# A change to a kernel

A Trainium2 kernel in Tile. Each change is traced through the code before it is run; then its result is given, and at the end why.

## The inputs

From the reference program:

~~~python
D_MODEL = 2048
BATCH = 1
SEQ = 512
DEPTH = 1
CTX_LEN = 256
GRID_W = 64
N_DIR = 2
D_MIX = D_MODEL
SSD_WIDTH = D_MIX // 2
GDN_WIDTH = D_MIX - SSD_WIDTH
SSD_HEAD_DIM = 64
SSD_HEADS = SSD_WIDTH // SSD_HEAD_DIM
SSD_GROUPS = 2
SSD_HEADS_PER_GROUP = SSD_HEADS // SSD_GROUPS
SSD_STATE = 128
SSD_CONV_DIM = SSD_WIDTH + 2 * SSD_GROUPS * SSD_STATE
GDN_HEAD_DIM = 128
GDN_HEADS = GDN_WIDTH // GDN_HEAD_DIM
GDN_CONV_DIM = 3 * GDN_WIDTH
CONV_K = 5
CHUNK = 128
EPS = 1e-6
OFF_XBC = D_MIX
OFF_DT = OFF_XBC + SSD_CONV_DIM
OFF_QKV = OFF_DT + N_DIR * SSD_HEADS
OFF_BETA = OFF_QKV + GDN_CONV_DIM
OFF_ALPHA = OFF_BETA + N_DIR * GDN_HEADS
IN_DIM = OFF_ALPHA + N_DIR * GDN_HEADS
DEPTH_2 = 2
PLE_DIM = 256
N_EVEN = (DEPTH_2 + 1) // 2
N_ODD = DEPTH_2 // 2
CHUNK_2 = 64
CONV_W = 4
A_DK = 128
A_WIDTH = D_MODEL // 2
A_HEADS = A_WIDTH // A_DK
A_DV = A_WIDTH // A_HEADS
A_QK = A_HEADS * A_DK
B_WIDTH = D_MODEL // 2
B_BLOCK = 128
B_BLOCKS = B_WIDTH // B_BLOCK
LRU_C = 8.0
def setup_inputs(seed=0):
    out = dict(first_inputs(seed))
    for name, value in second_inputs(seed + 1).items():
        if name != "x":
            out[name + "_2"] = value
    return out
def setup_inputs(seed=0):
    import zlib
    import numpy as np
    out = dict(_drawn_inputs(seed))
    spreads = {}
    factors = {'ctx': 3.457,
     'c_ctx': 4.806,
     'b_ada': 4.068,
     'post_norm_w': 3.183,
     'conv_ssd_b': 6.318,
     'ssd_d': 4.496,
     'ssd_norm_w': 3.596,
     'gdn_norm_w': 6.105,
     'e_norm_2': 4.794,
     'a_lb_logits_2': 8.0,
     'a_norm_2': 8.0,
     'b_conv_b_2': 3.45,
     'b_b_r_2': 8.0,
     'b_b_i_2': 5.551,
     'o_norm_2': 6.565,
     'c_conv_b_2': 200.0,
     'c_b_i_2': 64.0,
     'c_norm_2': 30.631,
     'ple_norm_2': 39.088,
     'final_norm_2': 20.534}
    for name, (base, spread) in spreads.items():
        noise = np.random.default_rng([zlib.crc32(name.encode()), seed]).standard_normal(out[name].shape)
        drawn = base * np.exp(spread * noise) if base else spread * noise
        out[name] = jnp.asarray(drawn.astype(out[name].dtype))
    for name, factor in factors.items():
        out[name] = (out[name] * factor).astype(out[name].dtype)
    return out
~~~

## The kernel

This version passes the check below. Parts that the changes do not touch are left out, as marked.

~~~python
import numpy as np
import concourse.bass as bass
import concourse.tile as tile
from concourse import mybir
from concourse.masks import make_identity
F32 = mybir.dt.float32
F32R = mybir.dt.float32r
AF = mybir.ActivationFunctionType
ALU = mybir.AluOpType
PSUM = bass.MemoryType.PSUM
DRAM = bass.MemoryType.DRAM
P = 128
EPS = 1e-6
FEED = dict(f0=20, q1=12, q2=8, q3=9, q4=9, ks=7, vn=7, sc=7, qk=8, so=4)
MUL, ADD, SUB, MAX, MIN = ALU.mult, ALU.add, ALU.subtract, ALU.max, ALU.min
# ... lines 16 to 61 left out
    sc = np.zeros((96, 4), f32)
# ... lines 63 to 110 left out
class Prog:
# ... lines 112 to 117 left out
    def consts(self):
# ... lines 119 to 130 left out
        for m, s in ((self.mU, 1), (self.mL, -1)):
            nc.gpsimd.memset(m, 1.0)
            nc.gpsimd.affine_select(out=m, in_=m, pattern=[[s, P]], compare_op=ALU.is_ge,
                                    fill=0.0, base=0, channel_multiplier=-s)
# ... lines 135 to 137 left out
    def gemm_steps(self, blocks, kc=16):
        nc, wp = self.nc, self.wp
# ... lines 140 to 144 left out
        for q in (self.order if kc == 16 else range(kc // qk)):
            sp = []
            for b in blocks:
                m = b["src"].shape[2]
                with self.tc.high_priority():
                    r = wp.tile([P, qk, m], F32, tag="wr", name="wr", bufs=self.wr_bufs)
                    nc.sync.dma_start(r, b["src"][:, q * qk:(q + 1) * qk, :])
                    hi = wp.tile([P, qk, m], F32R, tag="wh", name="wh", bufs=self.w_bufs)
                    lo = wp.tile([P, qk, m], F32R, tag="wl", name="wl", bufs=self.w_bufs)
                    nc.scalar.activation(out=hi, in_=r, func=AF.Copy)
                    nc.vector.tensor_tensor(out=lo, in0=r, in1=hi.bitcast(F32), op=SUB)
# ... lines 156 to 173 left out
    def gemm_tokens(self, src, done):
        nc, wp = self.nc, self.wp
        n = src.shape[2]
        ps = [self.pm.tile([P, 512], F32, tag="mm", name="mm") for _ in range(4)]
        ks = [4 * q + k for q in self.order for k in range(4)]
        for k0 in range(0, 16, 512 // n):
            kn = ks[k0:k0 + 512 // n]
            with self.tc.high_priority():
# ... lines 182 to 184 left out
                nc.scalar.activation(out=hi, in_=r, func=AF.Copy)
                nc.vector.tensor_tensor(out=lo, in0=r, in1=hi.bitcast(F32), op=SUB)
# ... lines 187 to 211 left out
        ps = self.pm.tile([P, 512], F32, tag="mm", name="mm")
        return dict(src=src, acts=[(hi, lo, ps[:m, :], id(ps))], done=done)
    def sc(self, name="sc"):
        return self.pq.tile([P, 512], F32, tag="sc", name=name)
    def split(self, raw, hi, lo, scale=None):
        nc = self.nc
        if scale is None:
            nc.scalar.activation(out=hi, in_=raw, func=AF.Copy)
            nc.vector.tensor_tensor(out=lo, in0=raw, in1=hi.bitcast(F32), op=SUB)
        else:
            nc.scalar.activation(out=hi, in_=raw, func=AF.Identity, scale=scale)
            nc.vector.scalar_tensor_tensor(out=lo, in0=raw, scalar=scale, in1=hi.bitcast(F32),
                                           op0=MUL, op1=SUB)
    def rsqrt_rows(self, acc, n, out, tmp):
        nc = self.nc
        N = acc.shape[-1]
        ps = self.sc("rs")
        nc.tensor.matmul(ps[:, :N], self.ones, acc, start=True, stop=True)
        v, tmp = tmp[0][:, :N], tmp[1][:, :N]
        nc.vector.tensor_scalar(out=v, in0=ps[:, :N], scalar1=1.0 / n, scalar2=EPS, op0=MUL, op1=ADD)
        self.tc.keep_in_program_order(nc.scalar.preload_act_table_set("natural_log_exp_and_others"))
        nc.scalar.activation(out=tmp, in_=v, func=AF.Ln)
        nc.scalar.activation(out=out, in_=tmp, func=AF.Exp, scale=-0.5)
        nc.scalar.activation(out=tmp, in_=out, func=AF.Square)
        nc.vector.scalar_tensor_tensor(out=tmp, in0=v, scalar=-0.5, in1=tmp, op0=MUL, op1=MUL)
        nc.vector.scalar_tensor_tensor(out=out, in0=tmp, scalar=1.5, in1=out, op0=ADD, op1=MUL)
    def transposes(self, ps, dst, srcs):
        nc = self.nc
        o = 0
        for s in srcs:
            a, b = s.shape
            nc.tensor.transpose(ps[:b, o:o + a], s, self.ident[:a, :a])
            o += a
    def startup(self):
        nc, D = self.nc, self.D
        self.xh, self.xl, self.ch, self.cl = [], [], [], []
        with self.tc.tile_pool(name="st", bufs=2, side="right") as st:
# ... lines 249 to 256 left out
            c4 = st.tile([P, 16, 4], F32R, name="c4", bufs=1)
            nc.scalar.activation(out=c4[:, :, 0:2], in_=cc, func=AF.Copy)
            nc.vector.tensor_tensor(out=c4[:, :, 2:4], in0=cc, in1=c4[:, :, 0:2].bitcast(F32), op=SUB)
# ... lines 260 to 262 left out
            def modulation(k):
                pr = self.sc("pr")
                for q in range(8):
# ... lines 266 to 269 left out
                    nc.scalar.activation(out=wh, in_=w, func=AF.Copy)
                    (nc.gpsimd if q % 4 == 3 else nc.vector).tensor_tensor(out=wl, in0=w, in1=wh.bitcast(F32), op=SUB)
                    for j in range(2):
                        for i, x in enumerate((wl, wh)):
                            nc.tensor.matmul(pr[0:4, 0:256], c4[:, 2 * q + j, :], x[:, j, :],
                                             start=(q + j + i == 0), stop=(q + j + i == 9))
                row = st.tile([4, 256], F32, name="row")
                nc.scalar.activation(out=row, in_=pr[0:4, 0:256], func=AF.Copy)
# ... lines 278 to 315 left out
            for s in (slice(256, 768), slice(0, 256)):
                tmp = [st.tile([P, 768], F32, name="sq")[:, 0:512] for i in range(2)]
                self.rsqrt_rows(acc[:, s], 2048, R[:, s], tmp)
# ... lines 319 to 341 left out
    def conv5(self, ps, is_lat, taps, bias, out, th):
# ... lines 343 to 351 left out
        nc.scalar.activation(out=pad[:, :, 2:n + 2], in_=pv, func=AF.Copy)
# ... lines 353 to 363 left out
        ps = self.pm.tile([P, 512], F32, tag="mm", name="mm")
        if share is None:
            pc, o = self.pm.tile([P, 512], F32, tag="mm", name="mmc"), 0
# ... lines 367 to 386 left out
    def small_done(self, ps, pc):
        nc, b1 = self.nc, self.b1
        with self.tc.tile_pool(name="sm", bufs=1, side="right") as st:
# ... lines 390 to 414 left out
            totb = tot.unsqueeze(2).to_broadcast([96, 6, P])
            v3 = lambda q: q.rearrange("p (c n) -> p c n", c=6)
            nc.vector.tensor_tensor(out=v3(x), in0=totb, in1=v3(a), op=SUB)
# ... lines 418 to 422 left out
            nc.vector.tensor_tensor(out=v3(de), in0=totb, in1=v3(a), op=SUB)
# ... lines 424 to 438 left out
            for src, s1, s2, g0 in ((a, self.AAs, self.AAg, 64), (sp, self.dts, self.beg, 32),
                                    (de, self.DEs, self.DEg, 64), (ea, self.EAs, self.EAg, 64)):
                for c0, c1 in ((0, 4), (4, 6)):
# ... lines 442 to 446 left out
                    nc.scalar.activation(out=s1[:, c0:c1], in_=qv[:, :, 0:32], func=AF.Copy)
                    nc.scalar.activation(out=s2[:, c0:c1], in_=qv[:, :, g0:g0 + 16], func=AF.Copy)
# ... lines 449 to 466 left out
    def to_tm(self, dst, lat, ctx, eng="act"):
        nc = self.nc
        for src, c0, n in ((ctx, 0, 2), (lat, 2, 4)):
# ... lines 470 to 472 left out
            nc.scalar.activation(out=dst[:, c0:c0 + n, :], in_=qv, func=AF.Copy)
    def ssd_cb(self):
# ... lines 475 to 482 left out
        for o, m in ((self.cbU, self.mU), (self.cbL, self.mL)):
            nc.vector.tensor_tensor(out=o, in0=qv, in1=m.unsqueeze(1).to_broadcast([P, 4, P]), op=MUL)
    def ssd_unit(self, u, xt):
        nc, sp = self.nc, self.sp
        h0 = 4 * u
        bc = lambda ap: ap.unsqueeze(2).to_broadcast([P, 4, 64])
# ... lines 489 to 492 left out
        for d in (1, 0):
# ... lines 494 to 496 left out
            for i, c in enumerate(order):
# ... lines 498 to 506 left out
                if i < 5:
# ... lines 508 to 513 left out
                    if H is None:
                        nc.scalar.activation(out=Hn, in_=ps[:, 0:256], func=AF.Copy)
# ... lines 516 to 520 left out
        for b in range(2):
# ... lines 522 to 524 left out
            nc.scalar.activation(out=o, in_=q, func=AF.Copy)
            nc.sync.dma_start(self.yr[2 * u + b], o)
    def ssd_diag(self, u, c, xt, y, yo, e, drow):
# ... lines 528 to 536 left out
        for r in range(4):
            f, b = h0 + r, 16 + h0 + r
            nc.vector.tensor_scalar(out=Rf[:, r], in0=Rf[:, r], scalar1=self.AAs[:, c, f:f + 1],
                                    scalar2=None, op0=SUB)
            nc.scalar.activation(out=Z[:, r], in_=self.cbL[:, c - 2], func=AF.Copy, scale=self.dts[:, c, b:b + 1])
            nc.vector.scalar_tensor_tensor(out=Rf[:, r], in0=Rb[:, r], scalar=self.AAs[:, c, b:b + 1],
                                           in1=Rf[:, r], op0=SUB, op1=MIN)
# ... lines 544 to 558 left out
    def gdn_prep(self, h):
# ... lines 560 to 569 left out
        for c in range(6):
            s = slice(c * P, (c + 1) * P)
            nc.gpsimd.tensor_scalar(out=E[:, s], in0=E[:, s], scalar1=self.AAg[:, c, h:h + 1],
                                    scalar2=None, op0=SUB)
            nc.vector.scalar_tensor_tensor(out=E[:, s], in0=Rb[:, s], scalar=self.AAg[:, c, 8 + h:9 + h],
                                           in1=E[:, s], op0=SUB, op1=MIN)
# ... lines 576 to 580 left out
        for c0, n in ((0, 4), (4, 2)):
            q = self.sc("kT")
            self.transposes(q, None, [kf[:, (c0 + i) * P:(c0 + i + 1) * P] for i in range(n)])
            nc.scalar.activation(out=kt[:, c0:c0 + n], in_=v6(q[:, :n * P]), func=AF.Copy)
# ... lines 585 to 597 left out
        for c0, n in ((0, 4), (4, 2)):
            q = self.sc("vT")
            self.transposes(q, None, [vf[:, (c0 + i) * P:(c0 + i + 1) * P] for i in range(n)])
            nc.vector.tensor_tensor(out=vt[:, c0:c0 + n], in0=v6(q[:, :n * P]),
                                    in1=ss[:, c0:c0 + n].unsqueeze(2).to_broadcast([P, n, P]), op=MUL)
# ... lines 603 to 614 left out
        for b in range(4):
            r = slice(32 * b, 32 * b + 32)
            nc.scalar.activation(out=Xc[r], in_=Xv[r, :, r], func=AF.Copy)
        xs = []
        for d in range(2):
            x = g.tile([P, 6, 32], F32, name=f"Xs{d}", bufs=1)
            nc.vector.tensor_tensor(out=x, in0=Xc, in1=self.Dg[:, h, d].unsqueeze(2).to_broadcast([P, 6, 32]),
# ... lines 622 to 627 left out
    def gdn_solve(self, h, g, eng):
# ... lines 629 to 636 left out
        for j in range(31):
            a, b = 31 - j, j + 1
            o = t[:, :a * b].rearrange("p (a b) -> p a b", b=b)
            eng.tensor_tensor(out=o, in0=T[:, j + 1:, j:j + 1].to_broadcast([n, a, b]),
                              in1=T[:, j:j + 1, 0:b].to_broadcast([n, a, b]), op=MUL)
            eng.tensor_tensor(out=T[:, j + 1:, 0:b], in0=T[:, j + 1:, 0:b], in1=o, op=SUB)
        nc.gpsimd.affine_select(out=T, in_=T, pattern=[[1, 32], [-1, 32]], compare_op=ALU.is_gt, fill=0.0,
                                base=0, channel_multiplier=0)
# ... lines 645 to 735 left out
    def gdn_load(self, h):
# ... lines 737 to 754 left out
        for b in range(4):
            nc.scalar.activation(out=W[0][R[b], :, R[b]], in_=(WB if b == 2 else WF)[R[b]], func=AF.Copy)
            nc.scalar.activation(out=W[1][R[b], :, R[b]], in_=WB[R[b]], func=AF.Copy)
        r1 = g.tile([P, 6, 32], F32, name="r1")
        r2 = g.tile([P, 6, 32], F32, name="r2")
        for b in range(4):
            nc.gpsimd.tensor_tensor(out=self.X32[R[b], :, R[b ^ 1]], in0=X[R[b], :, R[b ^ 1]],
                                    in1=D[b & 1][R[b]].unsqueeze(2).to_broadcast([32, 6, 32]), op=MUL)
        for a in range(2):
            nc.gpsimd.tensor_tensor(out=self.X64[H[a], :, H[1 - a]], in0=X[H[a], :, H[1 - a]],
                                    in1=D[a][H[a]].unsqueeze(2).to_broadcast([64, 6, 64]), op=MUL)
# ... lines 766 to 770 left out
        nc.scalar.activation(out=t1[R[0], :, 0:32], in_=ZF[R[0]], func=AF.Copy)
        nc.scalar.activation(out=t1[R[1], :, 32:64], in_=ZF[R[1]], func=AF.Copy)
        nc.scalar.activation(out=t1[R[2], :, 0:32], in_=ZB[R[2]], func=AF.Copy)
        nc.scalar.activation(out=t1[R[3], :, 32:64], in_=ZB[R[3]], func=AF.Copy)
        return dict(kf=kf, kt=kt, vt=vt, W=W, WF=WF, r1=r1, r2=r2)
    def gdn_merge(self, hd):
# ... lines 777 to 788 left out
        for b in range(4):
            nc.scalar.activation(out=self.X32[R[b], :, R[b ^ 1]], in_=q1[R[b]], func=AF.Copy)
        self.feed(FEED["q1"])
        fb = prod(32, W[0], qc)
        nc.scalar.activation(out=W[0][R[2], :, R[2]], in_=WF[R[2]], func=AF.Copy)
# ... lines 794 to 801 left out
        for a in range(2):
            nc.scalar.activation(out=self.X64[H[a], :, H[1 - a]], in_=q3[H[a]], func=AF.Copy)
        t2 = g.tile([P, 6, 64], F32, name="t2")
        nc.scalar.activation(out=t2[H[0]], in_=W[1][H[0], :, H[0]], func=AF.Copy)
        nc.scalar.activation(out=t2[H[1]], in_=W[0][H[1], :, H[1]], func=AF.Copy)
# ... lines 807 to 811 left out
    def load(self, pool, name, shape, src, bufs=1):
# ... lines 813 to 815 left out
    def gdn_step(self, h, hd, cs, S, last=False):
# ... lines 817 to 831 left out
        for d, c in enumerate(cs):
# ... lines 833 to 838 left out
            if c >= 2:
                vns[d] = g.tile([P, P], F32, name="vn", bufs=2)
                nc.scalar.activation(out=vns[d], in_=q[:, 0:P], func=AF.Copy, scale=self.Dg[:, h, d, c:c + 1])
# ... lines 842 to 845 left out
        for d, c in enumerate(cs):
# ... lines 847 to 849 left out
            if S[d] is None:
                nc.scalar.activation(out=Sn[d], in_=q[:, 0:P], func=AF.Copy)
# ... lines 852 to 861 left out
    def gdn_lat(self, h, hd, qf):
# ... lines 863 to 870 left out
        for y, m in ((g.tile([P, 512], F32, name="Yf"), self.mU), (E, self.mL)):
            nc.gpsimd.tensor_tensor(out=y.rearrange("p (c n) -> p c n", n=P), in0=E.rearrange("p (c n) -> p c n", n=P),
                                    in1=m.unsqueeze(1).to_broadcast([P, 4, P]), op=MUL)
# ... lines 874 to 892 left out
        for i in range(4):
            cs = 2 + i, 5 - i
            vn, Sn = self.gdn_step(h, hd, cs, S, last=(i == 3))
            for d, c in enumerate(cs):
# ... lines 897 to 899 left out
                if i < 2:
                    nc.scalar.activation(out=o[:, c - 2], in_=q[:, 0:P], func=AF.Copy)
# ... lines 902 to 1064 left out
    def merge(self):
# ... lines 1066 to 1069 left out
        with tc.tile_pool(name="mp", bufs=1, side="right") as g:
# ... lines 1071 to 1085 left out
            def done(m, ps):
                mg[m] = g.tile([P, 512], F32, name="mg", bufs=16)
                nc.scalar.activation(out=mg[m], in_=ps, func=AF.Copy)
# ... lines 1089 to 1093 left out
                nc.sync.dma_start(t, D["xT"][4 * q:4 * q + 4].rearrange("k p n -> p k n"))
                xr += [t[:, k] for k in range(4)]
            self.stage(D["w_out"], 16, done)
            self.rsqrt_rows(acc, 2048, acc, self.sqtmp(g))
            self.nple = 8
            a2 = self.R
            self.acts()
            for k in range(16):
                nc.vector.scalar_tensor_tensor(out=mg[k], in0=mg[k], scalar=gp[:, k:k + 1], in1=acc, op0=MUL, op1=MUL)
                nc.vector.tensor_tensor(out=mg[k], in0=mg[k], in1=xr[k], op=ADD)
                nc.sync.dma_start(self.h1D[k], mg[k])
                self.act(k, mg[k], self.v("e_norm", k))
                self.squares(g, k, mg[k], a2, nc.gpsimd)
                if k == 3:
                    for m in range(self.nple):
                        self.ple(0, m, g)
            self.norm_rows(a2, self.sqtmp(g))
    def ple_in(self, g, n):
        self.ph, self.pl = [], []
        for k in range(2 * n):
            r = self.load(g, "pr", [P, 512], self.D["pT"][k // 2, k % 2])
            hi = g.tile([P, 512], F32R, name="phi", bufs=2 * n)
            lo = g.tile([P, 512], F32R, name="plo", bufs=2 * n)
            self.split(r, hi, lo)
            self.ph.append(hi)
            self.pl.append(lo)
    def ple(self, i, m, g):
        nc = self.nc
        acc = self.pacc[i]
        def done(ps):
            t = g.tile([P, 512], F32, name="plt", bufs=2)
            nc.scalar.activation(out=t, in_=ps, func=AF.Copy)
            nc.sync.dma_start(self.plD[i][m], t)
            self.squares(g, m, t, acc, nc.gpsimd, "psq")
        self.gemm([dict(src=self.D["plew"][i, m], done=done,
                        acts=[(h, l, ps, id(ps)) for h, l, ps in
                              [(self.ph[2 * i:], self.pl[2 * i:], self.sc("pl"))]])], kc=2)
        if m == 15:
            self.rsqrt_rows(acc, 2048, self.rpl[i], self.sqtmp(g))
    def norm_rows(self, acc, tmp):
        nc = self.nc
        self.rsqrt_rows(acc, 2048, self.R, tmp)
        nc.vector.tensor_scalar(out=self.Rh, in0=self.R, scalar1=0.5, scalar2=None, op0=MUL)
    def columns(self, Rc):
        q = self.sc("Rc")
        for c in range(4):
            self.nc.tensor.matmul(q[:, c:c + 1], self.R[:, c * P:(c + 1) * P], self.ident[:, 0:1], start=True, stop=True)
        self.nc.vector.tensor_copy(Rc, q[:, 0:4])
    def scaled(self, pool, ps, rows, tag, bufs=2):
        t = pool.tile([P, 512], F32, tag=tag, name=tag, bufs=bufs)
        self.nc.vector.tensor_tensor(out=t, in0=ps, in1=rows, op=MUL)
        return t
    def silu_rows(self, pool, ps, tag, bufs=2, out=None):
        nc = self.nc
        zh = self.scaled(pool, ps, self.Rh, "zh")
        o = out if out is not None else pool.tile([P, 512], F32, tag=tag, name=tag, bufs=bufs)
        nc.scalar.activation(out=o, in_=zh, func=AF.Tanh)
        nc.vector.scalar_tensor_tensor(out=o, in0=o, scalar=1.0, in1=zh, op0=ADD, op1=MUL)
        return o
    def conv4(self, ps, taps, bias, out):
        nc = self.nc
        pad = self.pad4[self.np4 % 2]
        self.np4 += 1
        nc.vector.tensor_tensor(out=pad[:, 3:515], in0=ps, in1=self.R, op=MUL)
        nc.vector.tensor_scalar(out=out, in0=pad[:, 3:515], scalar1=taps[3], scalar2=bias, op0=MUL, op1=ADD)
        for j in range(3):
            nc.vector.scalar_tensor_tensor(out=out, in0=pad[:, j:j + 512], scalar=taps[j], in1=out, op0=MUL, op1=ADD)
    def pads4(self, pool):
        self.pad4 = [pool.tile([P, 515], F32, name=f"pad4{i}") for i in range(2)]
        self.np4 = 0
        for p in self.pad4:
            self.nc.gpsimd.memset(p[:, 0:3], 0.0)
    def even(self):
        nc, tc, D = self.nc, self.tc, self.D
        self.yF = self.dr.tile([16, P, 512], F32, name="yF2")
        with tc.tile_pool(name="ep", bufs=1, side="right") as g:
            self.g = g
            self.pads4(g)
            self.rm = g.tile([P, 512], F32, name="rm")
            nc.gpsimd.memset(self.rm, 1.0)
# ... lines 1174 to 1180 stand in the diff
                v = tmp.rearrange("p (b n) -> p b n", n=m)
                nc.gpsimd.memset(tmp, 1.0)
                nc.gpsimd.affine_select(out=v, in_=v, pattern=[[-2 * m, nb], [0, m]], compare_op=ALU.is_ge,
                                        fill=0.0, base=0, channel_multiplier=1)
                nc.gpsimd.affine_select(out=v, in_=v, pattern=[[2 * m, nb], [0, m]], compare_op=ALU.is_ge,
# ... lines 1186 to 1191 stand in the diff
            lb, kc, t0, t1 = c("lb"), c("kc"), c("lt0"), c("lt1")
            l0, l1 = self.v("lb0", 0, 8), self.v("lb1", 0, 8)
            nc.vector.tensor_tensor(out=t0, in0=l0, in1=l1, op=MAX)
            nc.vector.tensor_tensor(out=lb, in0=l0, in1=t0, op=SUB)
            nc.vector.tensor_tensor(out=t1, in0=l1, in1=t0, op=SUB)
            nc.scalar.activation(out=lb, in_=lb, func=AF.Exp)
            nc.scalar.activation(out=t1, in_=t1, func=AF.Exp)
            nc.vector.tensor_tensor(out=t0, in0=lb, in1=t1, op=ADD)
            nc.vector.reciprocal(out=t0, in_=t0)
            nc.vector.tensor_tensor(out=lb, in0=lb, in1=t0, op=MUL)
            nc.vector.tensor_tensor(out=t1, in0=t1, in1=t0, op=MUL)
            nc.vector.tensor_scalar(out=kc, in0=t1, scalar1=0.5, scalar2=None, op0=MUL)
            cn, hr, hi = c("cn"), c("hr"), c("hi")
            lam = self.v("lam", 0, 8)
            nc.vector.scalar_tensor_tensor(out=t0, in0=lam, scalar=-1.0, in1=lam, op0=MUL, op1=MAX)
            nc.scalar.activation(out=t0, in_=t0, func=AF.Exp, scale=-1.0)
            nc.scalar.activation(out=t0, in_=t0, func=AF.Ln, bias=self.ones[:, 0:1])
            nc.vector.tensor_scalar(out=cn, in0=lam, scalar1=-1.0, scalar2=0.0, op0=MUL, op1=MAX)
            nc.vector.tensor_tensor(out=cn, in0=cn, in1=t0, op=ADD)
            nc.vector.tensor_scalar(out=cn, in0=cn, scalar1=-4.0, scalar2=None, op0=MUL)
            nc.vector.tensor_scalar(out=hr, in0=self.v("bbr", 0, 8), scalar1=0.5, scalar2=None, op0=MUL)
            nc.vector.tensor_scalar(out=hi, in0=self.v("bbi", 0, 8), scalar1=0.5, scalar2=None, op0=MUL)
            bT = [None] * 8
            kT = [None] * 8
            def fa_done(h, ps):
                f = self.scaled(g, ps, self.Rh, "zh")
                b = bT[h] = g.tile([P, 512], F32, name="b", bufs=8)
                k = kT[h] = g.tile([P, 512], F32, name="k", bufs=8)
                nc.scalar.activation(out=f, in_=f, func=AF.Tanh)
                nc.vector.tensor_scalar(out=b, in0=f, scalar1=1.0, scalar2=kc[:, h:h + 1], op0=ADD, op1=MUL)
                nc.vector.tensor_scalar(out=k, in0=b, scalar1=-1.0, scalar2=t1[:, h:h + 1], op0=MUL, op1=ADD)
                if h % 4 == 3:
                    for j in range(h - 3, h + 1):
                        nc.scalar.activation(out=bT[j], in_=bT[j], func=AF.Ln, bias=lb[:, j:j + 1])
                    for j in range(h - 3, h + 1):
                        nc.vector.tensor_tensor_scan(out=bT[j], data0=self.rm, data1=bT[j], initial=0.0,
                                                     op0=MUL, op1=ADD)
            self.stage(D["e_in"][8:16], 8, fa_done)
            one = lambda j, done: self.gemm([self.lat(D["e_in"][j], self.xh, self.xl, done)])
            self.hsD = self.dr.tile([8, P, 512], F32, name="hsD")
            pend = []
            def xb_done(n):
                def f(ps):
                    xc = g.tile([P, 512], F32, tag="e", name="xc", bufs=2)
                    self.conv4(ps, [self.v(f"bc{i}", n) for i in range(4)], self.v("bcb", n), xc)
                    a = g.tile([P, 512], F32, name="a", bufs=2)
                    gx = g.tile([P, 512], F32, name="gx", bufs=2)
                    wr = self.load(g, "wr_", [P, P], D["bwr"][n])
                    wi = self.load(g, "wi_", [P, P], D["bwi"][n])
                    q = self.sc("rg")
                    nc.tensor.matmul(q, wr, xc, start=True, stop=True)
                    nc.scalar.activation(out=a, in_=q, func=AF.Tanh, scale=0.5, bias=hr[:, n:n + 1])
                    q = self.sc("rg")
                    nc.tensor.matmul(q, wi, xc, start=True, stop=True)
                    nc.scalar.activation(out=gx, in_=q, func=AF.Tanh, scale=0.5, bias=hi[:, n:n + 1])
                    nc.vector.scalar_tensor_tensor(out=gx, in0=gx, scalar=1.0, in1=xc, op0=ADD, op1=MUL)
                    nc.vector.tensor_scalar(out=a, in0=a, scalar1=1.0, scalar2=cn[:, n:n + 1], op0=ADD, op1=MUL)
                    nc.scalar.activation(out=xc, in_=a, func=AF.Tanh)
                    nc.scalar.activation(out=a, in_=a, func=AF.Exp)
                    u = g.tile([P, 512], F32, tag="qk2", name="u", bufs=2)
                    nc.scalar.activation(out=u, in_=a, func=AF.Square)
                    nc.vector.scalar_tensor_tensor(out=u, in0=u, scalar=1.0, in1=xc, op0=ADD, op1=MUL)
                    pend.append((n, a, gx, u))
                    if n % 2:
                        for _, _, _, u in pend:
                            nc.scalar.activation(out=u, in_=u, func=AF.Sqrt, scale=-1.0)
                        for j, a, gx, u in pend:
                            nc.vector.scalar_tensor_tensor(out=u, in0=gx, scalar=0.5, in1=u, op0=MUL, op1=MUL)
                            nc.vector.tensor_tensor_scan(out=u, data0=a, data1=u, initial=0.0, op0=MUL, op1=ADD)
                            nc.sync.dma_start(self.hsD[j], u)
                        pend.clear()
                return f
            Rc = g.tile([P, 4], F32, name="Rc")
            self.columns(Rc)
            def values(j):
                vt = [g.tile([P, 4, P], F32, name="vt", bufs=3) for _ in range(2)]
                def done(c, ps):
                    for i in range(2):
                        nc.scalar.activation(out=vt[i][:, c], in_=ps[:, i * P:(i + 1) * P], func=AF.Copy,
                                             scale=Rc[:, c:c + 1])
                self.gemm_tokens(D["e_v"][j], done)
                return vt
            for n in range(8):
                one(32 + n, xb_done(n))
            for h in range(8):
                box = {}
                def qd(ps):
                    box["q"] = self.silu_rows(g, ps, "qa", 2)
                def zd(ps):
                    box["z"] = self.silu_rows(g, ps, "za", 2)
                def zbd(ps):
                    y = self.silu_rows(g, ps, "zb", 2)
                    hs = self.load(g, "hs", [P, 512], self.hsD[h])
                    nc.vector.tensor_tensor(out=y, in0=y, in1=hs, op=MUL)
                    nc.sync.dma_start(self.yF[8 + h], y)
                one(h, qd)
                if h % 2 == 0:
                    vt = values(h // 2)
                else:
                    one(24 + h, zd)
                o = self.hgrn(h, box["q"], kT[h], bT[h], vt[h % 2])
                if h % 2 == 0:
                    one(24 + h, zd)
                one(40 + h, zbd)
                q = self.sc("oT")
                self.transposes(q, None, [o[:, c] for c in range(4)])
                y = g.tile([P, 512], F32, name="ya", bufs=1)
                nc.vector.scalar_tensor_tensor(out=y, in0=q, scalar=self.v("a_norm", h), in1=box["z"], op0=MUL, op1=MUL)
                nc.sync.dma_start(self.yF[h], y)
    def head_scale(self, g, o, n):
        nc = self.nc
        ss = g.tile([P, 4], F32, name="sso")
        junk = g.tile([P, n], F32, name="junk")
        for c in range(4):
            nc.scalar.activation(out=junk, in_=o[:, c], func=AF.Square, accum_out=ss[:, c:c + 1])
        nc.vector.tensor_scalar(out=ss, in0=ss, scalar1=1.0 / n, scalar2=EPS, op0=MUL, op1=ADD)
        nc.gpsimd.tensor_tensor(out=ss, in0=ss, in1=self.mhalf, op=ALU.pow)
        for c in range(4):
            nc.vector.tensor_scalar(out=o[:, c], in0=o[:, c], scalar1=ss[:, c:c + 1], scalar2=None, op0=MUL)
    def hgrn(self, h, q, k, b, vt):
        nc, g = self.nc, self.g
        c4 = lambda t: t.rearrange("p (c n) -> p c n", n=P)
        eb = g.tile([P, 512], F32, name="eb")
        nc.scalar.activation(out=eb, in_=b, func=AF.Exp)
        qd = g.tile([P, 512], F32, tag="qk2", name="qd", bufs=2)
        nc.vector.tensor_tensor(out=qd, in0=q, in1=eb, op=MUL)
        ke = g.tile([P, 512], F32, tag="qk2", name="ke", bufs=2)
        last = b[:, 127:512:128].unsqueeze(2).to_broadcast([P, 4, P])
        nc.vector.tensor_tensor(out=c4(ke), in0=last, in1=c4(b), op=SUB)
        nc.scalar.activation(out=ke, in_=ke, func=AF.Exp)
        nc.gpsimd.tensor_tensor(out=ke, in0=ke, in1=k, op=MUL)
        kt = g.tile([P, 4, P], F32, name="kt_")
        t = self.sc("kT")
        self.transposes(t, None, [ke[:, c * P:(c + 1) * P] for c in range(4)])
        nc.scalar.activation(out=kt, in_=c4(t), func=AF.Copy)
# ... lines 1327 to 1355 stand in the diff
            t = self.sc("oh")
            nc.tensor.matmul(t[:, 0:P], at[:, c], vt[:, c], start=True, stop=(S is None))
            if S is not None:
                nc.tensor.matmul(t[:, 0:P], qd[:, c * P:(c + 1) * P], S, start=False, stop=True)
            nc.scalar.activation(out=o[:, c], in_=t[:, 0:P], func=AF.Copy)
            if c < 3:
                t = self.sc("sh")
                nc.tensor.matmul(t[:, 0:P], kt[:, c], vt[:, c], start=True, stop=True)
                Sn = g.tile([P, P], F32, name="S", bufs=2)
                if S is None:
                    nc.scalar.activation(out=Sn, in_=t[:, 0:P], func=AF.Copy)
                else:
                    nc.vector.scalar_tensor_tensor(out=Sn, in0=S, scalar=eb[:, c * P + 127:c * P + 128],
                                                   in1=t[:, 0:P], op0=MUL, op1=ADD)
                S = Sn
        self.head_scale(g, o, P)
        return o
    def tail(self, i, wname, res, nxt, order):
        nc, tc, D = self.nc, self.tc, self.D
        with tc.tile_pool(name=f"tp{i}", bufs=1, side="right") as g:
            self.act_from(self.yF, order)
            H = g.tile([P, 16, 512], F32, name="hh")
            hh = [H[:, m] for m in range(16)]
            pn = g.tile([P, 16], F32, name="pn")
            nc.vector.tensor_scalar(out=pn, in0=self.v(f"ple{i}", 0, 16), scalar1=0.5, scalar2=None, op0=MUL)
            def done(m, ps):
                nc.sync.dma_start(hh[m], res[m])
                nc.vector.tensor_tensor(out=hh[m], in0=ps, in1=hh[m], op=ADD)
            if i == 0:
                self.ple_in(g, 2)
            self.stage(D[wname], 16, done, extra=range(self.nple, 32) if i == 0 else (),
                       filler=lambda m: self.ple(m // 16, m % 16, g))
            self.acts()
            for k in range(16):
                self.act(k, hh[k])
            def gdone(m, ps, c=slice(0, 512)):
                n = c.stop - c.start
                t = g.tile([P, 512], F32, name="plr", bufs=3)[:, :n]
                nc.sync.dma_start(t, self.plD[i][m][:, c])
                nc.vector.scalar_tensor_tensor(out=t, in0=t, scalar=pn[:, m:m + 1], in1=self.rpl[i][:, c], op0=MUL, op1=MUL)
                th = g.tile([P, 512], F32, name="th", bufs=2)[:, :n]
                nc.scalar.activation(out=th, in_=ps, func=AF.Tanh, scale=0.5)
                nc.vector.scalar_tensor_tensor(out=t, in0=th, scalar=1.0, in1=t, op0=ADD, op1=MUL)
                nc.vector.tensor_tensor(out=hh[m][:, c], in0=hh[m][:, c], in1=t, op=ADD)
            acc = g.tile([P, 512], F32, name="acc")
            if i == 0:
                self.stage(D["pgate"][i], 16, gdone)
                self.acts()
                for k in range(16):
                    nxt(k, hh[k])
                    self.squares(g, k, hh[k], acc)
                self.norm_rows(acc, self.sqtmp(g))
                return
            full = 16 - 5
            self.stage(D["pgate"][i], full, gdone)
            for k in range(full):
                self.squares(g, k, hh[k], acc)
            for c in slice(0, 256), slice(256, 512):
                xh, xl = [x[:, c] for x in self.xh], [x[:, c] for x in self.xl]
                for m in range(full, 16):
                    ps = self.pm.tile([P, 512], F32, tag="mm", name="mm")
                    self.gemm([dict(src=D["pgate"][i, m], acts=[(xh, xl, ps[:, 0:256], id(ps))],
                                    done=lambda ps: gdone(m, ps, c))])
                for k in range(full, 16):
                    self.squares(g, k, hh[k][:, c], acc[:, c])
                self.rsqrt_rows(acc[:, c], 2048, self.R[:, c], self.sqtmp(g))
                for k in range(16):
                    eng = nc.gpsimd if k % 4 == 3 and 0 else nc.vector
                    eng.scalar_tensor_tensor(out=hh[k][:, c], in0=hh[k][:, c], scalar=self.v("final", k),
                                             in1=self.R[:, c], op0=MUL, op1=MUL)
                    if k % 2 == 2 - 1:
                        ks = slice(k - 2 + 1, k + 1)
                        nc.sync.dma_start(self.out[ks, :, c].rearrange("k p n -> p k n"), H[:, ks, c])
    def odd(self):
        nc, tc, D = self.nc, self.tc, self.D
        self.yF = self.dr.tile([16, P, 512], F32, name="yF3")
        with tc.tile_pool(name="op", bufs=1, side="right") as g:
            self.g = g
            self.pads4(g)
            self.mhalf = g.tile([P, 4], F32, name="mhalf")
# ... lines 1436 to 1439 left out
            nc.vector.tensor_scalar(out=self.mneg, in0=self.mU, scalar1=1.0, scalar2=1e4, op0=SUB, op1=MUL)
# ... lines 1441 to 1457 left out
            def values(j):
                vt = [g.tile([P, 4, 257], F32, name="vt", bufs=4) for _ in range(2)]
                def done(c, ps):
                    for i in range(2):
                        nc.scalar.activation(out=vt[i][:, c, 0:256], in_=ps[:, i * 256:(i + 1) * 256], func=AF.Copy,
# ... lines 1463 to 1490 left out
            for h in range(8):
                box, gt = [], []
                bl = [(h, qk_done(h, box)), (8 + h, qk_done(8 + h, box))]
                if h == 0:
                    self.gemm([self.lat(D["o_small"], self.xh, self.xl, self.osmall)] +
                              [self.lat(D["o_in"][j], self.xh, self.xl, d) for j, d in bl])
                    self.columns(Rc)
                else:
                    for j, d in bl:
# ... lines 1500 to 1509 left out
    def osmall(self, ps):
# ... lines 1511 to 1520 left out
        nc.vector.scalar_tensor_tensor(out=b[f], in0=a[f], scalar=0.0, in1=b[f], op0=MIN, op1=SUB)
# ... lines 1522 to 1530 left out
        nc.vector.tensor_tensor(out=c, in0=bb, in1=m, op=SUB)
        nc.vector.tensor_tensor(out=d, in0=li, in1=bb, op=SUB)
# ... lines 1533 to 1539 left out
        nc.vector.tensor_tensor(out=v(gi), in0=v(c), in1=mst.unsqueeze(2).to_broadcast([8, 4, P]), op=ADD)
# ... lines 1541 to 1550 left out
        nc.vector.tensor_tensor(out=v(kw), in0=v(d), in1=c[:, 127:512:128].unsqueeze(2).to_broadcast([8, 4, P]), op=ADD)
# ... lines 1552 to 1562 left out
    def mlstm(self, h, q, k, vt):
        nc, g = self.nc, self.g
        dT, kwT, emT = self.tm
        c4 = lambda t: t.rearrange("p (c n) -> p c n", n=P)
# ... lines 1567 to 1569 left out
        for c in range(4):
            nc.scalar.activation(out=kw[:, c], in_=t[:, c * P:(c + 1) * P], func=AF.Copy, scale=kwT[:, c, h:h + 1])
# ... lines 1572 to 1586 left out
        for c in range(4):
# ... lines 1588 to 1592 left out
            nc.scalar.activation(out=o[:, c], in_=t[:, 0:257], func=AF.Copy)
            if c < 3:
# ... lines 1595 to 1597 left out
                if C is None:
                    nc.scalar.activation(out=Cn, in_=t[:, 0:257], func=AF.Copy)
# ... lines 1600 to 1625 left out
              tc.tile_pool(name="wp", bufs=1) as self.wp,
              tc.tile_pool(name="ap", bufs=16) as self.ap,
              tc.tile_pool(name="pm", bufs=4, space=PSUM) as self.pm):
# ... lines 1629 to 1678 left out
    I = {k: np.asarray(v) for k, v in inputs.items()}
# ... lines 1680 to 1691 left out
~~~

## The check

Each version is built for the chip and then run in the instruction-level simulator with its race detector on. The run must end, and the outputs must be finite and agree with the reference within bounds. A version can fail by a data race, a semaphore race, a deadlock, NaN or inf, wrong values, a read of memory that it has not written, or a refusal by the build. The simulator fills memory that was never written with NaN and refuses most reads of bytes that still belong to an earlier tile. Tile gives a tile its slot at its first write; tiles of one tag take their slots in the order in which the code first writes them, while other ready work may be reordered; a deadlock over slots is found when the kernel is built.

## Change 1, to the kernel above

~~~diff
--- before.py
+++ after.py
@@ -1174,7 +1174,7 @@
             nc.gpsimd.memset(self.rm[:, 0:512:128], 0.0)
             self.mhalf = g.tile([P, 4], F32, name="mhalf")
             nc.gpsimd.memset(self.mhalf, -0.5)
-            self.lm = {}
+            self.lm, self.lt = {}, {}
             tmp = g.tile([P, 64], F32, name="lmt")
             for m in (64, 32, 16, 8, 4, 2, 1):
                 nb = 64 // m
@@ -1186,6 +1186,13 @@
                                         fill=0.0, base=m - 1, channel_multiplier=-1)
                 self.lm[m] = g.tile([P, 64], mybir.dt.uint8, name=f"lm{m}")
                 nc.vector.tensor_copy(self.lm[m], tmp)
+                nc.gpsimd.memset(tmp, 1.0)
+                nc.gpsimd.affine_select(out=v, in_=v, pattern=[[-2 * m, nb], [0, m]], compare_op=ALU.is_ge,
+                                        fill=0.0, base=-m, channel_multiplier=1)
+                nc.gpsimd.affine_select(out=v, in_=v, pattern=[[2 * m, nb], [0, m]], compare_op=ALU.is_ge,
+                                        fill=0.0, base=2 * m - 1, channel_multiplier=-1)
+                self.lt[m] = g.tile([P, 64], mybir.dt.uint8, name=f"lu{m}")
+                nc.vector.tensor_copy(self.lt[m], tmp)
             self.im = g.tile([P, P], mybir.dt.uint8, name="im")
             nc.vector.tensor_copy(self.im, self.ident)
             c = lambda n: g.tile([P, 8], F32, name=n)
@@ -1327,29 +1334,33 @@
         at = g.tile([P, 4, P], F32, name="at")
         nc.gpsimd.memset(at, 0.0)
         for m in (64, 32, 16, 8, 4, 2, 1):
-            nb = 256 // m
-            bl = lambda x: x.rearrange("p (b s n) -> p b s n", s=2, n=m)
+            bl = lambda x: x.rearrange("p (i b s n) -> p i b s n", i=2, s=2, n=m)
             e = g.tile([P, 512], F32, tag="e", name="e", bufs=2)
-            ref = bl(b)[:, :, 0, m - 1:m].to_broadcast([P, nb, m])
-            nc.gpsimd.tensor_tensor(out=bl(e)[:, :, 0], in0=ref, in1=bl(b)[:, :, 0], op=SUB)
-            nc.vector.tensor_tensor(out=bl(e)[:, :, 1], in0=bl(b)[:, :, 1], in1=ref, op=SUB)
+            e0, e1 = bl(e)[:, :, :, 0], bl(e)[:, :, :, 1]
+            ref = bl(b)[:, :, :, 0, m - 1:m].to_broadcast([P, 2, 128 // m, m])
+            nc.gpsimd.tensor_tensor(out=e0, in0=ref, in1=bl(b)[:, :, :, 0], op=SUB)
+            nc.vector.tensor_tensor(out=e1, in0=bl(b)[:, ::-1, :, 1], in1=ref[:, ::-1], op=SUB)
             nc.scalar.activation(out=e, in_=e, func=AF.Exp)
-            nc.gpsimd.tensor_tensor(out=bl(e)[:, :, 0], in0=bl(e)[:, :, 0], in1=bl(k)[:, :, 0], op=MUL)
-            nc.vector.tensor_tensor(out=bl(e)[:, :, 1], in0=bl(e)[:, :, 1], in1=bl(q)[:, :, 1], op=MUL)
+            nc.gpsimd.tensor_tensor(out=e0, in0=e0, in1=bl(k)[:, :, :, 0], op=MUL)
+            nc.vector.tensor_tensor(out=e1, in0=e1, in1=bl(q)[:, ::-1, :, 1], op=MUL)
             t = self.sc("lv")
-            for c in range(4):
-                ec = e[:, c * P:(c + 1) * P]
-                nc.tensor.matmul(t[:, c * 64:(c + 1) * 64].rearrange("p (b n) -> p b n", n=m), ec, bl(ec)[:, :, 1],
+            for p in range(2):
+                nc.tensor.matmul(t[:, p * P:(p + 1) * P], e[:, p * P:(p + 1) * P], e[:, 256 + p * P:256 + (p + 1) * P],
                                  start=True, stop=True)
-            for c in range(4):
-                nc.vector.copy_predicated(out=bl(at[:, c])[:, :, 1],
-                                          mask=self.lm[m].rearrange("p (b n) -> p b n", n=m),
-                                          data=t[:, c * 64:(c + 1) * 64].rearrange("p (b n) -> p b n", n=m))
+            for i, mask in (0, self.lm[m]), (1, self.lt[m]):
+                bl = lambda x: x.rearrange("p c (b s n) -> p c b s n", s=2, n=m)[:, :, :, 1 - i]
+                nc.vector.copy_predicated(
+                    out=bl(at[:, 2 * i:2 * i + 2]),
+                    mask=mask.rearrange("p (b n) -> p b n", n=m).unsqueeze(1).to_broadcast([P, 2, 64 // m, m]),
+                    data=bl(c4(t)[:, 0:2]))
         t = self.sc("dg")
         for c in range(4):
             s = slice(c * P, (c + 1) * P)
             nc.tensor.matmul(t[:, s], k[:, s], q[:, s], start=True, stop=True)
         nc.vector.copy_predicated(out=at, mask=self.im.unsqueeze(1).to_broadcast([P, 4, P]), data=c4(t))
+        t = self.sc("aT")
+        self.transposes(t, None, [at[:, 2], at[:, 3]])
+        nc.scalar.activation(out=at[:, 2:4], in_=t[:, 0:256].rearrange("p (c n) -> p c n", n=P), func=AF.Copy)
         o = g.tile([P, 4, P], F32, name="o")
         S = None
         for c in range(4):
~~~

### Trace

**Step 1. The hunks.**
- Hunk 1, `even`: adds the dict `self.lt`.
- Hunk 2, `even`: per m, refills `tmp` ([P,64] f32, tag `lmt`) on GpSimd with two `affine_select`, and copies it into a new uint8 tile `lu{m}` ([P,64], pool `ep`).
- Hunk 3, `hgrn`: `bl` gains a leading dim i=2; the s=1 half `e1` of `e` (tag `e`, bufs 2) is filled from the opposite i half by `::-1`; four matmuls become two [128,128] ones into `t` (pool `pq`, tag `sc`); four `copy_predicated` become two; a new PSUM tile `aT` takes transposes of `at[:, 2]`, `at[:, 3]`, copied back into `at[:, 2:4]`.

**Step 2. The new mask.** The value tested is base + channel_multiplier·p + pattern. The old `lm` keeps p − 2m·b ≥ 0 and m − 1 − p + 2m·b ≥ 0, so p in [2mb, 2mb+m−1], the s=0 half of block b; the base of its first select is the printed 0. The new `lt` keeps −m + p − 2mb ≥ 0 and 2m − 1 − p + 2mb ≥ 0, so p in [2mb+m, 2mb+2m−1]. For m=64: b=0, p 64..127. For m=8, b=3: p 56..63. For m=1, b=63: p 127. That is the s=1 half. The memset of `tmp` follows the VectorE read for `lm`; both touch one tile, and Tile tracks that write-after-read. All 64 columns of `lu{m}` are written before `hgrn`. Seven tiles of 64 B per partition add 448 B; no total can be formed.

**Step 3. What `e` holds.** i splits 512 columns into 0..255 (chunks 0,1) and 256..511 (chunks 2,3); b counts 128//m blocks per half, 2·(128/m)·2·m = 512, matching `ref`'s [P,2,128//m,m]. `e0` at its own position holds k·exp(ref − b). `e1` at (i,b) holds q·exp(b − ref) of (1−i,b), since `bl(b)[:, ::-1]`, `ref[:, ::-1]` and `bl(q)[:, ::-1]` are reversed together. So e chunk 0 = {k of chunk 0, q of chunk 2}, chunk 1 = {k1, q3}, chunk 2 = {k2, q0}, chunk 3 = {k3, q1}. `e0` and `e1` cover all 512 columns before the `Exp`. Is any exponent now positive? b is a running sum of `Ln` of a value lb + (1+tanh)·kc ≤ lb + t1 = 1, so it falls inside a chunk; ref − b on s=0 and b − ref on s=1 are both ≤ 0, with each value paired to its own block's ref. No overflow.

**Step 4. The matmuls.** p=0: lhsT is e chunk 0, rhs is columns 256..383, e chunk 2; output `t[:, 0:128]`. p=1: chunk 1 against columns 384..511; output `t[:, 128:256]`. Entry t[x,y] with x in s=0 and y in s=1 of the same block is k_p[x]·q_p[y]: the key-by-query layout of `at`. With x in s=1 and y in s=0 it is q_{p+2}[x]·k_{p+2}[y]: chunk p+2, transposed. Each matmul has `start=True, stop=True`. The Trainium skill, "PSUM — Partial Sum Buffer", states that a `first_mm` clears bits and not data, so the second leaves the first's 128 columns intact. Cross-block entries are products of finite factors and are masked off.

**Step 5. The predicated copies.** i=0: s index 1−0 = 1, out is `at[:, 0:2]` at query columns, data is `c4(t)[:, 0:2]` at the same columns, mask `lm` (partition in s=0 of the same block). That reproduces the old writes for chunks 0,1. i=1: s index 0, out `at[:, 2:4]`, mask `lt` (partition in s=1), so at[:,2][query,key] receives chunk 2's value from t chunk 0 and at[:,3] chunk 3's from t chunk 1. Only columns 0..255 of `t` are read, the ones written. The inner `bl` uses i while i is current, and the outer `bl` is rebound at the top of each m trip. Shapes agree: m=64 gives [P,2,1,64], m=8 [P,2,8,8], m=1 [P,2,64,1]. One input is in PSUM, all operands start at partition 0, and three free dims are used.

**Step 6. Are the new access patterns legal?** For `bl(b)[:, ::-1, :, 1]` the free dims are step −256 count 2, step 2m count 128/m, step 1 count m, starting at column 256+m. For m=64 it reads 320..383, 448..511, then 64..127, 192..255; for m=1 it reads 257..511 odd, then 1..255 odd. All stay within the row. `ref[:, ::-1]` starts at 256+m−1 with an inner step 0. The Trainium skill, "SBUF — State Buffer", records VectorE reads with a backward step in a later dim running as written on trn2, and a 16-bit step field, which −256 fits. All three reversed operands are on `nc.vector`; GpSimd gets only forward 3-dim patterns. Whether slicing accepts `::-1` after `to_broadcast`, and whether `copy_predicated` takes three strided free dims, the Trainium skill does not say; this stays the open build risk.

**Step 7. Diagonal and transpose.** The `dg` copy writes the diagonal of all four chunks; a transpose keeps a diagonal in place. `at` is fully written by `memset(at, 0.0)`, so the transposes read no unwritten bytes. `transposes` puts `at[:, 2]` at `t[:, 0:128]` and `at[:, 3]` at `t[:, 128:256]`, fp32 into an fp32 tile. The copy back depends on both transposes through `t`, so it cannot overwrite a source still being read. Chunks 2,3 then hold [key,query], as `matmul(t[:, 0:P], at[:, c], vt[:, c])` needs as lhsT.

**Step 8. Slots and order.** The `aT` tile needs one `sc` slot; `dg`'s last reader is the `copy_predicated` that also precedes the transposes, so one free slot suffices and no cycle forms. The definition of `pq` is left out. Each `lv` tile dies after its two copies. GpSimd reads in `e0` stay on the partitions each core owns. GpSimd and VectorE write interleaved, disjoint columns of `e`, ordered against the `Exp` by Tile's tracking. The removed matmuls and copies carried no explicit waits.

**Step 9. Forecast.** No fault follows from the printed lines: masks, pairing, coverage and the final layout match the old values. The remaining possibility is a build refusal of the reversed or 4-D patterns. The riskiest new access is `ref[:, ::-1]` paired with the swapped q half; it is closed by `[:, :, :, 1 - i]` with `self.lt[m]` and the transpose back into `at[:, 2:4]`. The version is expected to pass.

Verdict before the run: it passes the check (chance of passing: 80 in 100).

### Result

The version passed the check.

## Why change 1 passed

A near version deadlocked:

~~~text
DeadlockException: Deadlock detected!
Tile at_16979 (needed by I-16980, InstMemset from kernel.py::1335) is waiting for a slot of tag 'at' (without tag= or offset=, a tile's tag is its name) of pool 'ep' (bufs=1); all of that tag's slots are held by at_16511.
Tile wr__15527 (needed by I-15528, InstDMACopy from kernel.py::814) is waiting for a slot of tag 'wr_' (without tag= or offset=, a tile's tag is its name) of pool 'ep' (bufs=1); all of that tag's slots are held by wr__15429.
[cut]
~~~

From that version to this one:

~~~diff
--- before.py
+++ after.py
@@ -1192,5 +1192,5 @@
                 nc.gpsimd.affine_select(out=v, in_=v, pattern=[[2 * m, nb], [0, m]], compare_op=ALU.is_ge,
                                         fill=0.0, base=2 * m - 1, channel_multiplier=-1)
-                self.lt[m] = g.tile([P, 64], mybir.dt.uint8, name=f"lt{m}")
+                self.lt[m] = g.tile([P, 64], mybir.dt.uint8, name=f"lu{m}")
                 nc.vector.tensor_copy(self.lt[m], tmp)
             self.im = g.tile([P, P], mybir.dt.uint8, name="im")
~~~

The change adds seven mask tiles to pool `ep`, which is opened with `bufs=1`. The deciding rule is in the message: without `tag=` or `offset=`, a tile's tag is its name, and a tag with `bufs=1` has one slot. The line that keeps this right is `name=f"lu{m}"`; no other printed tile of `ep` bears such a name.

The near version used `name=f"lt{m}"`. At m = 1 that is `lt1`, the name in `c("lt1")` for `t1`. The mask is written first and holds the slot until the last `copy_predicated` that reads it, in the last `hgrn`. The first write of `t1`, `nc.vector.tensor_tensor(out=t1, in0=l1, in1=t0, op=SUB)`, waits for that slot. `fa_done` needs `t1` and `kc` to form `kT` and `bT`, and every `hgrn` needs those before its masked copies. That closes the cycle.

The message is cut and does not name `lt1`. The waits on `at` and `wr_` are likely downstream: the held `at` is released only after the last matmul of its `hgrn` that reads it, and `wr` is read by a matmul on `xc`, likely stuck behind the blocked VectorE work. The same `at` and `wr_` lines stand in the passing kernel, where `t1` has its slot alone and the holders drain.

Values hold because `[:, :, :, 1 - i]` pairs with `self.lt[m]` and the transpose restores `at[:, 2:4]`.

The trace in hindsight. Steps 2 to 7 decided the values. The trace missed one real risk: step 2 never compared the names `lu{m}` with the other tags of `ep`, where `lt1` stands, and step 8 examined only `sc` slots. Step 8 noted that the definition of `pq` is left out, but its argument needs only one free slot. Step 3's bound rests on `fa_done`, `lb`, `kc` and `t1`, which are printed. The pass settles step 6's doubt for the build and simulator only for the patterns written here: `::-1` after `to_broadcast` and these `copy_predicated` operands are accepted. Their behaviour on the chip is not run.

To carry over. When a change adds tiles without `tag=` to a `bufs=1` pool, expand every formatted name over its loop values and compare it with the pool's other names; where the tag has one slot, a long-lived tile written before another tile of the same tag that its readers depend on deadlocks the build.
